# A change to a kernel

A Trainium2 kernel in raw Bass. Each change is traced through the code before it is run; then its result is given, and at the end why.

## The inputs

From the reference program:

~~~python
D_MODEL = 1024
BATCH = 1
SEQ = 128
DEPTH = 2
DEC_BATCH = 1
DEC_SEQ = 1024
PAST_LEN = 128
GRID_W = 64
HEAD_DIM = 64
H_ATTN = 6
KV_ATTN = 2
H_MLSTM = 4
H_NBHD = 6
D_FF = 4 * D_MODEL
Q_BLOCK = 128
MLSTM_CHUNK = 64
NA_ROWS = 8
NA_COLS = 16
ROPE_THETA = 10000.0
EPS = 1e-6
N_MOD = 6
W_ATTN = H_ATTN * HEAD_DIM
W_KV = KV_ATTN * HEAD_DIM
W_MLSTM = H_MLSTM * HEAD_DIM
W_NBHD = H_NBHD * HEAD_DIM
MIX_WIDTH = W_ATTN + W_MLSTM + W_NBHD
N_GATES = 4 * H_MLSTM
IN_SPLITS = (W_ATTN, W_KV, W_KV, W_MLSTM, W_MLSTM, W_MLSTM, W_MLSTM, N_GATES, W_NBHD, W_NBHD, W_NBHD)
IN_WIDTH = sum(IN_SPLITS)
kernel_name = "hybrid_diffusion_gqa_mlstm_natten_step"
~~~

The reference program's inputs, by name, type and shape:

~~~text
x_prompt: float32 [1, 128, 1024]
x_sample: float32 [1, 1024, 1024]
c: float32 [1, 1024]
cache_k_attn: float32 [1, 2, 128, 2, 64]
cache_v_attn: float32 [1, 2, 128, 2, 64]
cache_k_nbhd: float32 [1, 2, 128, 6, 64]
cache_v_nbhd: float32 [1, 2, 128, 6, 64]
state_mlstm_C: float32 [1, 2, 2, 4, 64, 64]
state_mlstm_n: float32 [1, 2, 2, 4, 64]
state_mlstm_m: float32 [1, 2, 2, 4]
c_ctx: float32 [1024]
w_ada: float32 [2, 1024, 6144]
b_ada: float32 [2, 6144]
g_pre_mix: float32 [2, 1024]
g_post_mix: float32 [2, 1024]
g_pre_ffn: float32 [2, 1024]
g_post_ffn: float32 [2, 1024]
w_in: float32 [2, 1024, 2832]
q_norm_attn: float32 [2, 64]
k_norm_attn: float32 [2, 64]
mlstm_gate_bias: float32 [2, 16]
mlstm_out_norm: float32 [2, 4, 64]
nbhd_rel_bias: float32 [2, 6, 15, 31]
w_out: float32 [2, 1024, 1024]
w_ffn_up: float32 [2, 1024, 4096]
w_ffn_down: float32 [2, 4096, 1024]
~~~

## The kernel

This version passes the check below. Parts that the changes do not touch are left out, as marked.

~~~python
from contextlib import ExitStack
import concourse.bass as bass
import concourse.mybir as mybir
import numpy as np
ALU = mybir.AluOpType
ACT = mybir.ActivationFunctionType
AX = mybir.AxisListType
F32 = mybir.dt.float32
F32R = mybir.dt.float32r
P = 128
D = 1024
KD = D // P
# ... lines 13 to 20 left out
HD = 64
# ... lines 22 to 62 left out
def shape_constants():
    f = np.float32
    ident = np.eye(P, dtype=f)
# ... lines 66 to 78 left out
    causal = np.zeros((P, 2, P), f)
    causal[:, 0] = np.where(s[:, None] <= s[None, :], 0, NEG)
    causal[:, 1] = np.where(s[:, None] >= s[None, :], 0, NEG)
    row_select = np.zeros((P, 2, 3, P), f)
    for part in range(2):
        for d in range(2):
            for a in range(3):
                row_select[6 * part + 3 * d + a, d, a] = -1
# ... lines 87 to 101 left out
    return {
        "ident": ident, "cos": cos.copy(), "sin": sin.copy(), "causal": causal,
        "outside": np.where(neighbourhood_tables()[1], 0, NEG).astype(f), "row_select": row_select,
# ... lines 105 to 108 left out
        self.eng, self.sem, self.n = eng, sem, 0
# ... lines 110 to 113 left out
def build(nc, I, O):
    sems = {}
    with ExitStack() as ctx:
        sem_stack = ExitStack()
        dve_step = act_step = pool_step = None
        def sem(name):
            if name not in sems:
                sems[name] = sem_stack.enter_context(nc.semaphore(name))
            return sems[name]
# ... lines 123 to 161 left out
        ident = sb("ident_sb", [P, P])
        causal = sb("causal_sb", [P, 2, P], ctx, F32R)
        row_select = sb("row_select_sb", [P, 2, 3, P], ctx, F32R)
        ident_r = sb("ident_rounded", [P, P], ctx, F32R)
# ... lines 166 to 202 left out
        causal_given = gate_flat[:, 2304:2304 + 2 * P].rearrange("p (d t) -> p d t", d=2)
        select_given = gate_flat[:, 2304 + 2 * P:2304 + 8 * P].rearrange("p (d a n) -> p d a n", d=2, a=3)
# ... lines 205 to 242 left out
        A_PIECES = [(OFF_A + 384,), (OFF_A + 512,)] + [(OFF_A + g * HD, OFF_A + (3 + g) * HD) for g in range(3)]
        B_PIECES = [(OFF_B + o,) for o in (256, 384, 512, 640, 0, 128)]
# ... lines 245 to 255 left out
        for l in range(DEPTH):
# ... lines 257 to 296 left out
            class Modulation:
                QUARTER = D // 4
# ... lines 299 to 317 left out
                def sem(self, name):
                    return sem(f"{self.tag}_{name}")
                def clear_rows(self, pool):
# ... lines 321 to 323 left out
                    pool.sem_inc(self.sem("rows_cleared"), 1)
                def load_rows(self, sp):
# ... lines 326 to 331 left out
                    for v in self.gates:
                        of, n = self.vectors[v]
                        for j in range(4):
                            part = I["g_post"][of:of + 1, n // 3, j * self.QUARTER:(j + 1) * self.QUARTER]
                            sp.dma_start(self.gpost[32 * j:32 * j + 2, n // 3, :], part.to_broadcast([2, self.QUARTER])).then_inc(self.sem("g_post_loaded"), 16)
# ... lines 337 to 356 left out
                def turn_row(self, pe, v):
# ... lines 358 to 360 left out
                    for m in range(2):
                        mm = pe.transpose(self.turned_at[:, m * P:(m + 1) * P], self.row[:, v % 2, m * P:(m + 1) * P], ident[:, :])
                    mm.then_inc(self.sem("turned"), 1)
                def take_row(self, act, v):
# ... lines 365 to 367 left out
                    elif v - 2 in self.gates:
# ... lines 369 to 437 left out
            def attention(tag, units, queries, n_turned, at, n_keys, counts):
# ... lines 439 to 474 left out
                def tensor(pe):
                    def turn_queries(p, i):
                        pe.wait_ge(out_done, p)
                        for m in range(3):
                            mm = pe.transpose(q_turned(p)[:, m, :], mix[:, i - 1, m * P:(m + 1) * P], ident[:, :])
                        mm.then_inc(sem("a_q_turned"), 1)
                    def scores(i):
                        if i == 0:
                            pe.wait_ge(sem("p_evicted"), counts["jobs"] - 1)
                            pe.wait_ge(sem("p_lowered"), counts["split"] - 1)
                            pe.wait_ge(sem("p_turned_copied"), counts["turns"])
                        elif i == 1:
                            pe.wait_ge(sem("p_evicted"), counts["jobs"])
# ... lines 488 to 499 left out
                    def turn(i):
                        pe.wait_ge(exp_done, i + 1)
                        for gi, e, n, a, b in units[i]["groups"]:
                            for k in range(a, b):
                                mm = pe.transpose(PTp(i, k, k + 1), P_sb[:, i % 2, k * P:(k + 1) * P], ident[:, :])
                            mm.then_inc(turned, 1)
                    def apply(p):
# ... lines 507 to 518 left out
                        pe.transpose(rden_p(p), spread[:, p % 2, :, :].rearrange("p j d -> p (j d)"), ident[:, :]).then_inc(rden_turned, 1)
                    scores(0)
                    scores(1)
                    for p in range(nu // 2):
# ... lines 523 to 529 left out
                        elif turned_after(p - 1):
# ... lines 531 to 606 left out
            def strip_attention(tag, units, own):
# ... lines 608 to 629 left out
                def tensor(pe):
# ... lines 631 to 642 left out
                    def turn(i):
# ... lines 644 to 646 left out
                        for k in range(units[i]["n"] // P):
                            mm = pe.transpose(PTp(i)[:, k * P:(k + 1) * P], P_sb[:, i % 4, k * P:(k + 1) * P], ident[:, :])
                        mm.then_inc(turned, 1)
                    def apply(p):
# ... lines 651 to 661 left out
                        pe.transpose(rden_p(p), spread[:, p % 2, :, :].rearrange("p j d -> p (j d)"), ident[:, :]).then_inc(rden_turned, 1)
# ... lines 663 to 719 left out
                        dve_step(dve.reciprocal(rden[:, s:s + 2], den[:, s:s + 2]))
                        if p >= 2:
                            dve.wait_ge(rden_turned, p - 1)
                        dve.tensor_copy(spread[:, p % 2, :, :], rden[:, s:s + 2].unsqueeze(2).to_broadcast([P, 2, HD])).then_inc(rden_spread, 1)
                    def output(p):
                        u = units[2 * p]
                        dve.wait_ge(rden_copied, p + 1)
                        a, b = out_p(p), rden_T[:, p % 2, :]
                        if u["table"] is not None:
                            a, b = (x.rearrange("p (r c) -> p r c", c=STRIP) for x in (a, b))
                        dve.tensor_tensor(u["out"], a, b, ALU.mult).then_inc(out_done, 1)
                    for i in range(4):
                        maximum(i)
                    for p in range(nu // 2):
                        copy(dve, 2 * p + 1)
                        spread_rden(p)
                        for i in (2 * p + 4, 2 * p + 5):
                            if i < nu:
                                maximum(i)
                        if p >= 1:
                            output(p - 1)
                    output(nu // 2 - 1)
                return tensor, scalar, vector
            def project_and_attend():
                pieces = PIECES
                NA, NB = len(A_PIECES), len(B_PIECES)
                jobs = [("piece", p, n) for p in range(NA) for n in range(3)] + [("gates", t, 0) for t in range(NT)]
# ... lines 747 to 752 stand in the diff
                AT_PROMPT_SCORES, AT_PROMPT_TURN, AT_PROMPT_APPLY = 59, 61, 63
                AT_QUERIES = (57, len(jobs) - 3, len(jobs) - 3, len(jobs) - 2, len(jobs) - 1)
                GATES_DONE = 3 * NA + NT
                staged = [q for q, (kind, p, n) in enumerate(jobs) if kind == "piece" and p < NA + NB]
                turned_jobs = [q for q, (kind, p, n) in enumerate(jobs) if kind == "piece" and p < NA + 4]
                C_FIRST = first_job[NA + NB]
                scaled = [NA + NB + c for c in range(9) if c % 3 == 2]
                split_jobs = [q for q, (kind, p, n) in enumerate(jobs) if kind == "piece" and p >= NA + NB and (p - NA - NB) % 3]
                turns, place_of = [], {}
                for q, (kind, p, n) in enumerate(jobs):
                    c = p - NA - NB
                    if q in turned_jobs:
                        turns.append((q + 1, "job", q))
                    elif kind == "piece" and c >= 0 and n == 2 and c % 3 == 0:
                        turns += [(q + 1, "rows", (c // 3, e)) for e in range(3)]
                    elif kind == "piece" and c >= 0 and n == 2 and c % 3 == 1:
                        turns.append((q + 1, "prompt", c // 3))
                for i, (_, what, x) in enumerate(turns):
                    place_of[what, x] = i
                AT_TURN, AT_ENDS, AT_LIMITS, AT_COLUMNS = 32, 34, 36, 41
                AT_LOG, AT_EXP, AT_SIGMOID = 30, 38, C_FIRST
                AT_CTX = (3, 6, 9)
                AT_KEYS = (46, 49, 52, 55)
                KEY_TILES = ((0, 1, 2), (3, 4, 5), (6, 7, 8), (CTX_SLOT,))
                TILES = [PROMPT] + list(range(LAT))
                with ExitStack() as own:
                    og_hi = sb("p_og_hi", [P, KD, 272], own, F32R)
# ... lines 780 to 804 left out
                    def piece(at, *shape):
# ... lines 806 to 809 left out
                    raw_, at = piece(0, NT, 16)
                    raw = raw_.rearrange("p (t g) -> p t g", t=NT)
                    e1_, at = piece(at, NT, 8)
                    e1 = e1_.rearrange("p (t h) -> p t h", t=NT)
                    gates_in, at = piece(at, 2, 2, 64)
                    IG, at = piece(at, P)
                    B_, at = piece(at, P)
                    A_, at = piece(at, P)
                    M_, at = piece(at, P)
                    WI, at = piece(at, P)
                    AE, at = piece(at, P)
                    EM, at = piece(at, P)
                    carry_limit, at = piece(at, P)
                    in_order_, at = piece(at, 4, P)
                    in_order = in_order_.rearrange("p (q s) -> p q s", q=4)
                    MT, at = piece(at, P)
                    ends, at = piece(at, 2)
                    ends_placed, at = piece(at, 2, NT)
                    spread_limit, at = piece(at, NT)
                    row_small, at = piece(at, 8)
                    limit, neg_last, dec = row_small[:, 0:1], row_small[:, 1:2], row_small[:, 2:3]
                    dec_placed, at = piece(at, 4, NT)
                    chunk_small, at = piece(at, 64)
# ... lines 833 to 853 left out
                    counts = {"jobs": len(jobs), "split": len(split_jobs), "turns": len(turns)}
# ... lines 855 to 881 left out
                    def first_loads(sp):
                        sp.dma_start(ident[:, :], I["ident"]).then_inc(sem("first_constants_loaded"), 16)
# ... lines 884 to 893 left out
                        for t, k in ((causal_given, "causal"), (select_given, "row_select"), (chunk_tables[:, :], "chunk_tables")):
                            sp.dma_start(t, I[k]).then_inc(sem("constants_loaded"), 16)
                        sp.wait_ge(sem("in_turned"), NT)
                    def first_tensor(pe):
                        pe.wait_ge(sem("first_constants_loaded"), 32)
                        pe.wait_ge(sem("cond_ready"), 1)
                        for t in range(NT):
                            pe.wait_ge(sem("in_normed"), t + 1)
                            if t >= 2:
                                pe.wait_ge(sem("in_copied_dve"), t - 1)
                                pe.wait_ge(sem("in_copied_act"), t - 1)
                            for k in range(KD):
                                mm = pe.transpose(x_turned(t, k // 4)[:, k % 4, :], x[:, t, k * P:(k + 1) * P], ident[:, :])
                            mm.then_inc(sem("in_turned"), 1)
                            if t >= 6:
                                mods.multiply_piece(pe, t - 6)
                        for v in range(2):
                            for k in range(KD):
                                if v * KD + k >= 3:
                                    mods.multiply_piece(pe, v * KD + k)
                                if v == 1 and k == 3:
                                    mods.turn_row(pe, 0)
                            mods.add_bias(pe, v)
                        mods.turn_row(pe, 1)
                    def first_scalar(act):
                        act.dma_start(condT[:, :, :], I["condT"]).then_inc(sem("cond_loaded"), 16)
                        act.wait_ge(sem("cond_loaded"), 16)
                        act.activation(cond_e[:, :, :], condT[:, :, 0:2], ACT.Exp, scale=-1.0).then_inc(sem("cond_exp"), 1)
                        act.wait_ge(sem("small_cleared"), 1)
                        for t in range(NT + 2):
                            if t < NT:
                                act.wait_ge(sem(f"in_x_loaded{t}"), 16)
                                act_step(act.activation(junk, x[:, t, :], ACT.Square, accum_out=ssq[:, t:t + 1]))
                                act.sem_inc(sem("in_squared"), 1)
                            if t >= 2:
                                act.wait_ge(sem("in_turned"), t - 1)
# ... lines 930 to 942 stand in the diff
                                    i = act.activation(src[:, a:z], src[:, a:z], ACT.Identity, bias=shift, scale=scale)
                            i.then_inc(sem("in_high"), 1)
                    def first_pool(pool):
                        pool_step(pool.memset(small[:, :], 0.0))
                        pool.sem_inc(sem("small_cleared"), 1)
                        pool_step(pool.memset(minus_half[:, :], -0.5))
                        pool_step(pool.memset(ones[:, :], 1.0))
                        mods.clear_rows(pool)
                        for t in range(NT):
                            pool.wait_ge(sem("in_squared"), t + 1)
                            pool_step(pool.tensor_scalar(rstd[:, t:t + 1], ssq[:, t:t + 1], 1.0 / D, EPS, ALU.mult, ALU.add))
                            pool.tensor_tensor(rstd[:, t:t + 1], rstd[:, t:t + 1], minus_half[:, 0:1], ALU.pow).then_inc(sem("in_rstd"), 1)
                    def first_vector(dve):
                        dve.wait_ge(sem("cond_exp"), 1)
                        dve_step(dve.tensor_scalar(cond_e[:, :, :], cond_e[:, :, :], 1.0, None, ALU.add))
                        dve_step(dve.reciprocal(cond_e[:, :, :], cond_e[:, :, :]))
                        dve.tensor_tensor(condT[:, :, 0:2], condT[:, :, 0:2], cond_e[:, :, :], ALU.mult).then_inc(sem("cond_ready"), 1)
                        for t in range(NT + 2):
                            if t < NT:
                                dve.wait_ge(sem("in_rstd"), t + 1)
                                dve.tensor_scalar(x[:, t, :], x[:, t, :], rstd[:, t:t + 1], None, ALU.mult).then_inc(sem("in_normed"), 1)
                            if t >= 2:
                                dve.wait_ge(sem("in_turned"), t - 1)
                                dve.tensor_copy(given_tile(t - 2, 0), x_turned(t - 2, 0)).then_inc(sem("in_copied_dve"), 1)
                        mods.take_turned_whole(dve, 0)
                        mods.take_turned_whole(dve, 1)
                        for n in range(3):
# ... lines 970 to 985 stand in the diff
                        return ps[:, 4 + i % 2, 0:CW]
                    def stage_of(q):
                        return stage[:, staged.index(q) % 4, :]
                    def keeps_columns(p):
                        return NA <= p < NA + 2 or NA + 4 <= p < NA + NB
                    def stage_stores_before(x):
                        return sum(1 for y in range(x % 4, x, 4) if keeps_columns(jobs[staged[y]][1]))
                    def in_strips(to, tokens, n):
                        latents = to[:, 0:LAT * P].rearrange("p (s r c) -> p r s c", r=ROWS, c=STRIP)[:, 6 * n:min(6 * n + 6, ROWS)]
                        n_lat = 384 if n < 2 else 256
                        parts = [(latents, tokens[:, 0:n_lat].rearrange("p (r s c) -> p r s c", s=LAT, c=STRIP))]
                        return parts + ([(to[:, LAT * P:TOK], tokens[:, 256:384])] if n == 2 else [])
                    with nc.Block() as block:
                        @block.sync
                        def _(sp):
                            def store_job(q):
                                p, n = jobs[q][1:]
                                cc, x = slice(n * CW, (n + 1) * CW), staged.index(q)
                                if keeps_columns(p):
                                    sp.wait_ge(sem("p_evicted"), q + 1)
                                    to = b_kT_dram[p - NA] if p < NA + 2 else b_qT_dram[p - NA - 4]
                                    sp.dma_start(to[:, cc], stage_of(q)).then_inc(sem(f"p_stage_stored{x % 4}"), 16)
                                if p < NA + 4:
                                    i = turned_jobs.index(q)
                                    sp.wait_ge(sem("p_turned_copied"), i + 1)
                                    to = (b_k_dram if p < NA + 2 else b_v_dram)[:, 3 * n:3 * n + 3, (p - NA) % 2 * P:(p - NA) % 2 * P + P]
                                    sp.dma_start(to, stage_t[:, i % 3, :].rearrange("t (a c) -> t a c", a=3)).then_inc(sem(f"p_turned_stored{i % 3}"), 16)
                            def store_piece(p):
                                if NA <= p < NA + NB:
                                    for n in range(3):
                                        store_job(first_job[p] + n)
                                elif p >= NA + NB:
                                    c = p - NA - NB
# ... lines 1019 to 1047 left out
                            for p in range(len(pieces)):
# ... lines 1049 to 1060 left out
                                if p == NA + NB + 6:
                                    sp.wait_ge(sem("b_output_gate"), NT)
                                    sp.dma_start(og_dram.rearrange("p (t n) -> p t n", t=NT), OG[:, :, 0:256]).then_inc(sem("p_og_stored"), 16)
                                if p == NA + NB + 2:
# ... lines 1065 to 1068 left out
                                    for d in range(2):
                                        sp.dma_start(O["new_m"][l, d], m_out[32 * d:32 * d + 4, PROMPT:NT]).then_inc(sem("p_rest_stored"), 16)
                                        for part, rows in enumerate((MT_high, MT_low)):
                                            sp.dma_start(stabiliser_dram[part, d].rearrange("t h s -> (t h) s"), rows[64 * d:64 * d + 36, :].bitcast(F32)).then_inc(sem("p_rest_stored"), 16)
# ... lines 1073 to 1076 left out
                            for s in range(4):
                                sp.wait_ge(sem(f"p_stage_stored{s}"), 16 * sum(1 for x, q in enumerate(staged) if x % 4 == s and keeps_columns(jobs[q][1])))
                            for s in range(3):
                                sp.wait_ge(sem(f"p_turned_stored{s}"), 16 * sum(1 for i in range(3 * NA, len(turned_jobs)) if i % 3 == s))
# ... lines 1081 to 1093 left out
                        def _(pe):
# ... lines 1095 to 1122 left out
                            def turn(i, what, x):
# ... lines 1124 to 1128 left out
                                elif what == "rows":
                                    pair, e = x
                                    c = 3 * pair
                                    pe.wait_ge(sem("p_evicted"), last_job[NA + NB + c] + 1)
# ... lines 1133 to 1136 left out
                                for m, block_ in enumerate(blocks):
                                    mm = pe.transpose(turned_to(i)[:, m * P:(m + 1) * P], block_, ident[:, :])
                                mm.then_inc(sem("p_turned"), 1)
                            def turn_context(pair):
# ... lines 1141 to 1144 left out
                                pe.transpose(ps[:, 6, 0:P], ctx_k[:, pair, :], ident[:, :]).then_inc(sem("c_ctx_turned"), 1)
                            def turn_keys(e):
                                if e >= 2:
                                    pe.wait_ge(sem("a_keys_low"), e - 1)
                                elif e == 0:
# ... lines 1150 to 1152 left out
                                for m, t in enumerate(KEY_TILES[e]):
                                    a = a_ctx_k if t == CTX_SLOT else mix[:, t, 384:512]
                                    mm = pe.transpose(ps[:, 6 + e % 2, m * P:(m + 1) * P], a, ident[:, :])
                                mm.then_inc(sem("a_keys_turned"), 1)
                            def turn_gates():
                                pe.wait_ge(sem("b_gates_ready"), 1)
                                for i in range(2):
                                    mm = pe.transpose(ps[:, 6, i * P:(i + 1) * P], gates_in[:, i * P:(i + 1) * P], ident[:, :])
# ... lines 1161 to 1167 left out
                            def turn_columns():
                                pe.wait_ge(sem("b_rows_ready"), 1)
                                for q in range(4):
                                    pe.transpose(ps[:, 6, q * P:(q + 1) * P], in_order[:, q, :], ident[:, :])
# ... lines 1172 to 1176 left out
                            def turn_queries(i):
# ... lines 1178 to 1181 left out
                                elif i <= 2:
                                    pe.wait_ge(sem("prompt_out_done"), 1)
                                for m in range(3):
                                    mm = pe.transpose(ps[:, 6 + i % 2, m * P:(m + 1) * P], mix[:, TILES[i], m * P:(m + 1) * P], ident[:, :])
# ... lines 1186 to 1195 left out
                            def prompt_turn():
                                pe.wait_ge(sem("prompt_exp_done"), 1)
                                for u in range(6):
                                    mm = pe.transpose(prompt_S(u), prompt_P[:, u, :], ident[:, :])
                                mm.then_inc(sem("prompt_probs_turned"), 1)
                            def prompt_apply():
# ... lines 1202 to 1206 left out
                                for g_ in range(3):
                                    mm = pe.transpose(prompt_bank(1)[:, g_, :], prompt_spread[:, g_, :, :].rearrange("p j d -> p (j d)"), ident[:, :])
# ... lines 1209 to 1211 left out
                            for q, (kind, p, n) in enumerate(jobs):
# ... lines 1213 to 1225 left out
                                elif q == AT_ENDS:
                                    gather_ends()
                                elif q == AT_LIMITS:
                                    spread_limits()
                                elif q == AT_COLUMNS:
# ... lines 1231 to 1233 left out
                                elif q == AT_PROMPT_TURN:
                                    prompt_turn()
                                elif q == AT_PROMPT_APPLY:
# ... lines 1237 to 1242 left out
                        def _(act):
                            def piece_high(p):
                                if p >= 3:
                                    act.wait_ge(sem(f"p_loaded{p % 3}"), 16 * projection_loads(p))
                                elif l == 0:
# ... lines 1248 to 1253 left out
                            def evict(q, kind, p, n):
# ... lines 1255 to 1257 left out
                                elif p < NA + NB:
# ... lines 1259 to 1263 left out
                                    act.mul(stage_of(q), bank(q, CW), SCALE if NA <= p < NA + 2 else 1.0).then_inc(sem("p_evicted"), 1)
                                else:
                                    c = p - NA - NB
# ... lines 1267 to 1269 left out
                                    elif n == 0 and c == 0:
                                        for x in range(4):
                                            act.wait_ge(sem(f"p_stage_stored{x}"), 16 * sum(1 for y, j in enumerate(staged) if y % 4 == x and keeps_columns(jobs[j][1])))
                                        for x in range(3):
                                            act.wait_ge(sem(f"p_turned_stored{x}"), 16 * sum(1 for i in range(3 * NA, len(turned_jobs)) if i % 3 == x))
                                    elif n == 0:
# ... lines 1276 to 1284 left out
                            def take_turned(i, what, x):
# ... lines 1286 to 1297 left out
                                _, p, n = jobs[x]
                                tiles = slice(3 * n, 3 * n + 3)
                                if p == 0:
                                    to = mix[:, tiles, 384:512]
                                elif p == 1:
                                    if l == 0 and n == 0:
                                        act.wait_ge(sem("constants_rounded"), 1)
                                    to = a_V[:, tiles, :]
                                elif p < NA:
                                    to = mix[:, tiles, (p - 2) * P:(p - 1) * P]
                                else:
                                    before = sum(1 for y in range(3 * NA, i) if y % 3 == i % 3)
                                    if before:
                                        act.wait_ge(sem(f"p_turned_stored{i % 3}"), 16 * before)
                                    to = stage_t[:, i % 3, :].rearrange("t (a c) -> t a c", a=3)
                                act.copy(to, rows).then_inc(sem("p_turned_copied"), 1)
                            def keys_high(e):
                                act.wait_ge(sem("a_keys_turned"), e + 1)
                                n = len(KEY_TILES[e]) * P
                                at = KEY_TILES[e][0] * P
                                high_parts(act, ps[:, 6 + e % 2, 0:n], k=a_KH[:, :, at:at + n]).then_inc(sem("a_keys_high"), 1)
                            def queries_high(i):
                                act.wait_ge(sem("a_q_turned"), i + 1)
                                high_parts(act, ps[:, 6 + i % 2, 0:384].rearrange("p (m n) -> p m n", m=3), q=queries(i)).then_inc(sem("a_q_high"), 1)
                            def gates_high():
                                act.wait_ge(sem("og_loaded"), 16)
                                act.copy(og_hi[:, :, :], og_raw).then_inc(sem("og_hi"), 1)
                            if l == 0:
                                first_scalar(act)
# ... lines 1327 to 1344 stand in the diff
                                    if at == q:
                                        take_turned(i, what, x)
                                if q in AT_CTX:
                                    pair = AT_CTX.index(q)
                                    act.wait_ge(sem("c_ctx_turned"), pair + 1)
                                    act.copy(ctx_hi[:, pair, :], ps[:, 6, 0:P]).then_inc(sem("c_ctx_high"), 1)
                                if q in AT_KEYS:
                                    keys_high(AT_KEYS.index(q))
                                for i, at in enumerate(AT_QUERIES):
                                    if at == q:
                                        if i:
                                            act.wait_ge(sem("p_projected"), LO0_FREE)
                                        queries_high(i)
                                if q == AT_PROMPT_SCORES:
                                    act.wait_ge(sem("prompt_max_ready"), 1)
                                    act.wait_ge(sem("b_columns_copied"), 1)
                                    for u in range(6):
                                        a = act.activation(prompt_P[:, u, :], prompt_S(u), ACT.Exp, bias=prompt_nmax[:, u:u + 1],
                                                           accum_out=prompt_den[:, u:u + 1])
                                    a.then_inc(sem("prompt_exp_done"), 1)
                                elif q == AT_PROMPT_TURN:
                                    act.wait_ge(sem("prompt_probs_turned"), 1)
                                    act.copy(prompt_PT[:, 0:3, :], prompt_bank(0)).then_inc(sem("prompt_probsT_copied_act"), 1)
                                elif q == AT_PROMPT_APPLY:
                                    act.wait_ge(sem("prompt_applied"), 1)
                                    act.copy(prompt_rden_T, prompt_bank(1)).then_inc(sem("prompt_rden_copied"), 1)
                                if q == AT_LOG:
                                    act.wait_ge(sem("b_gate_abs"), 1)
                                    act_step(act.activation(e1, e1, ACT.Exp, scale=-1.0))
                                    act.activation(e1, e1, ACT.Ln, bias=1.0).then_inc(sem("b_gate_ln"), 1)
                                elif q == AT_EXP:
                                    act.wait_ge(sem("b_arguments"), 1)
                                    act.activation(WI, M_, ACT.Exp, scale=-1.0, bias=limit)
                                    act.activation(AE, A_, ACT.Exp, bias=neg_last)
                                    act.activation(EM, EM, ACT.Exp)
                                    act.activation(dec, dec, ACT.Exp).then_inc(sem("b_exponentials"), 1)
                                elif AT_SIGMOID <= q < AT_SIGMOID + NT:
                                    t = q - AT_SIGMOID
                                    act.activation(OG[:, t, 0:256], OG[:, t, 0:256], ACT.Exp, scale=-1.0).then_inc(sem("b_sigmoid_exp"), 1)
                            attend_scalar(act)
                        @block.gpsimd
                        def _(pool):
                            def piece_low(p):
                                pool.wait_ge(sem("piece_hi"), p + 1)
                                if p >= 2:
                                    pool.wait_ge(sem("p_projected"), last_job[p - 2] + 1)
                                pool.tensor_tensor(w_lo[:, p % 2, :], w_raw[:, p % 3, :], w_hi[:, p % 2, :].bitcast(F32), ALU.subtract).then_inc(sem("piece_lo"), 1)
                            def scale_query(p):
                                pool.wait_ge(sem(f"p_loaded{p % 3}"), 16 * projection_loads(p))
                                slot = w_raw[:, p % 3, :]
                                pool_step(pool.tensor_scalar(slot, slot, SCALE, None, ALU.mult))
# ... lines 1396 to 1403 stand in the diff
                            pool_step(pool.memset(gates_in, 0.0))
# ... lines 1405 to 1411 stand in the diff
                                if 2 <= t < LAT + 2:
                                    u = t - 2
                                    if u >= 2:
                                        pool.wait_ge(sem("a_rotated"), u - 1)
                                    pool.wait_ge(sem("a_normed"), u + 1)
                                    pool.tensor_tensor(r1[:, u % 2, :].rearrange("p (h d) -> p h d", d=HD), mix[:, u, 0:512].rearrange("p (h d) -> p h d", d=HD),
                                                       cos[:, u:u + 1, :].to_broadcast([P, 8, HD]), ALU.mult).then_inc(sem("a_cosines_applied"), 1)
                                if t < NT:
                                    pool.wait_ge(sem("p_turned_copied"), 3 * NA - 2 + t // 3)
                                    if t >= 2:
                                        pool.wait_ge(sem("a_squares_summed"), t - 1)
                                    pool.tensor_tensor(sq[:, t % 2, :], mix[:, t, 0:512], mix[:, t, 0:512], ALU.mult).then_inc(sem("a_squared"), 1)
                                if 1 <= t <= NT:
                                    u = t - 1
                                    pool.wait_ge(sem("a_squares_summed"), t)
                                    pool_step(pool.tensor_scalar(rs[:, u, :], ss[:, u, :], 1.0 / HD, EPS, ALU.mult, ALU.add))
                                    pool.tensor_tensor(rs[:, u, :], rs[:, u, :], minus_half[:, 0:8], ALU.pow).then_inc(sem("a_rstd"), 1)
                                if t == NT - 2:
                                    piece_low(NA + 2)
                            for p in range(NA + 3, len(pieces)):
                                if p + 1 in scaled:
                                    scale_query(p + 1)
                                piece_low(p)
                                if p == NA + NB + 4:
                                    pool.wait_ge(sem("piece_lo"), p + 1)
                                    pool.wait_ge(sem("a_rotated"), NT)
                                    clear_low(pool, a_KL)
                                    pool.sem_inc(sem("a_low_cleared"), 1)
# ... lines 1440 to 1443 left out
                            pool.sem_inc(sem("prompt_out_copied"), 1)
# ... lines 1445 to 1449 left out
                        def _(dve):
# ... lines 1451 to 1455 left out
                            def norm_and_rotate(t):
# ... lines 1457 to 1462 left out
                                if t == PROMPT:
                                    dve.sem_inc(sem("a_rotated"), 1)
                                    return
                                q16 = HD // 4
                                for part in range(2):
                                    src = Z.rearrange("p (h f s d) -> p h f s d", f=2, s=2, d=q16)[:, :, :, 1 - part, :]
                                    dst = r2.rearrange("p (h f s d) -> p h f s d", f=2, s=2, d=q16)[:, :, :, part, :]
                                    tab = sin[:, t:t + 1, :].rearrange("p a (f s d) -> p a f s d", f=2, s=2)[:, :, :, part, :]
# ... lines 1471 to 1473 left out
                                dve.sem_inc(sem("a_rotated"), 1)
# ... lines 1475 to 1490 left out
                            dve.sem_inc(sem("b_gate_abs"), 1)
# ... lines 1492 to 1500 left out
                            dve.sem_inc(sem("b_gates_ready"), 1)
# ... lines 1502 to 1512 left out
                            dve.sem_inc(sem("b_ends_ready"), 1)
# ... lines 1514 to 1520 left out
                            dve.sem_inc(sem("b_limits_ready"), 1)
# ... lines 1522 to 1529 left out
                            dve.sem_inc(sem("b_arguments"), 1)
# ... lines 1531 to 1536 left out
                            dve.sem_inc(sem("b_stabiliser_done"), 1)
# ... lines 1538 to 1542 left out
                            dve.sem_inc(sem("b_rows_ready"), 1)
# ... lines 1544 to 1553 left out
                            dve.sem_inc(sem("b_columns_copied"), 1)
                            def lower(q):
                                _, p, n = jobs[q]
                                c = p - NA - NB
# ... lines 1558 to 1565 left out
                            def output_gate(t):
# ... lines 1567 to 1571 left out
                                dve.sem_inc(sem("b_output_gate"), 1)
                            for q in range(C_FIRST, len(jobs)):
# ... lines 1574 to 1587 left out
                                elif q == AT_PROMPT_TURN:
# ... lines 1589 to 1593 left out
                                elif q == AT_PROMPT_APPLY:
# ... lines 1595 to 1601 left out
            def mixer_c():
                with ExitStack() as own:
# ... lines 1604 to 1626 left out
                    with nc.Block() as block:
# ... lines 1628 to 1631 left out
                        def _(pool):
                            clear_low(pool, c_sets[1][2])
                            pool.sem_inc(sem("c_low_cleared"), 1)
# ... lines 1635 to 1641 left out
                            pool.sem_inc(sem("m_rows_cleared"), 1)
                            pool.wait_ge(out_done, 18)
                            pool_step(pool.memset(b_state, 0.0))
                            pool.sem_inc(sem("b_state_cleared"), 1)
# ... lines 1646 to 1672 left out
            def mixer_b():
                with ExitStack() as own:
# ... lines 1675 to 1704 left out
                    with nc.Block() as block:
                        @block.tensor
                        def _(pe):
                            def scores(i):
# ... lines 1709 to 1717 left out
                                pe.matmul(ps[:, 2, :].rearrange("p (h t) -> p h t", h=4), ident_r[:, :], causal[:, d:d + 1, :].to_broadcast([P, 4, P]), start=True, stop=False)
                                pe.matmul(ps[:, 2, :], row_select[:, d, t // 3, :], m_rows[:, t % 3, :], start=False, stop=True).then_inc(sem("b_masked"), 1)
# ... lines 1720 to 1767 left out
                        def _(act):
                            def square_sums(i):
# ... lines 1770 to 1774 left out
                                for h in range(4):
                                    part = slice(h * HD, (h + 1) * HD)
                                    a = act.activation(squares[:, n % 2, part], mix_b[:, t, part], ACT.Square, accum_out=ss[:, t, h:h + 1])
                                a.then_inc(sem("b_out_summed"), 1)
                            for i, (d, t, c) in enumerate(work):
# ... lines 1780 to 1795 left out
                                elif q == 0 and v - 1 in mods.columns:
# ... lines 1797 to 1904 left out
            def tail():
# ... lines 1906 to 1941 left out
                with ExitStack() as own:
# ... lines 1943 to 1962 left out
                    with nc.Block() as block:
                        @block.sync
                        def _(sp):
# ... lines 1966 to 1976 left out
                            def load_piece(i):
# ... lines 1978 to 1985 left out
                                elif up_at(i) is not None:
# ... lines 1987 to 2017 left out
                        def _(pe):
                            def turn_b(t):
                                if t >= 2:
                                    pe.wait_ge(sem("mix_lo"), t - 1)
                                for k in range(2):
                                    mm = pe.transpose(turned_b(t)[:, k, :], mix_b[:, t, k * P:(k + 1) * P], ident[:, :])
                                mm.then_inc(sem("mix_b_turned"), 1)
                            def turn(u, r):
# ... lines 2026 to 2028 left out
                                elif u == 0:
                                    pe.wait_ge(sem("mix_lo"), NT)
                                elif u < 3 and r == 0:
                                    pe.wait_ge(sem("modulated0"), u)
                                elif u < 3 or r == 0:
# ... lines 2034 to 2036 left out
                                for k in range(4 * r, 4 * r + 4):
                                    mm = pe.transpose(turned_to(u, r, k), y[:, u % 3, k * P:(k + 1) * P], ident[:, :])
# ... lines 2039 to 2092 left out
                            def last_down():
# ... lines 2094 to 2107 left out
                                pe.sem_inc(sem("piece_done"), 2)
# ... lines 2109 to 2125 left out
                        def _(act):
# ... lines 2127 to 2146 left out
                            def take_sums(u):
# ... lines 2148 to 2154 left out
                                elif e >= 1:
                                    act.wait_ge(sem("x_new"), u - 2)
                                act.copy(y[:, i, 0:512], ps[:, 2 * i, :]).then_inc(sem("sum_taken0"), 1)
                            def squares_y(u):
# ... lines 2159 to 2161 left out
                                act.sem_inc(sem("y_squares"), 1)
                            def squares_x(u):
                                act.wait_ge(sem("x_new"), u + 1)
                                act_step(act.activation(junk, x[:, u % 3, :], ACT.Square, accum_out=ssq2[:, u:u + 1]))
                                act.sem_inc(sem("x_squares"), 1)
# ... lines 2167 to 2207 left out
                        def _(pool):
                            def piece_low(i):
                                pool.wait_ge(sem("piece_hi"), i + 1)
                                if i >= 3:
                                    pool.wait_ge(sem("piece_done"), i - 2)
                                pool.tensor_tensor(w_lo[:, i % 3, :], raw[:, i % 3, :], w_hi[:, i % 3, :].bitcast(F32), ALU.subtract).then_inc(sem("piece_lo"), 1)
# ... lines 2214 to 2217 left out
                            piece_low(0)
                            piece_low(1)
                            for s in range(STEPS):
                                if s + 2 < N_PIECES:
                                    piece_low(s + 2)
# ... lines 2223 to 2356 left out
~~~

## The check

Each version is built for the chip and then run in the instruction-level simulator with its race detector on. The run must end, and the outputs must be finite and agree with the reference within bounds. A version can fail by a data race, a semaphore race, a deadlock, NaN or inf, wrong values, a read of memory that it has not written, or a refusal by the build. The simulator fills memory that was never written with NaN and refuses most reads of bytes that still belong to an earlier tile. The race detector takes semaphore waits and drains, with what follows from them, as order. Queue order serves between TensorE's matmuls and transposes, except in the row-tile case below; on another engine it does not order a compute instruction's write after an earlier compute instruction's read, whatever the distance. It also counts as data races, when nothing orders them, two engines on one PSUM bank and 32-partition quadrant, reads included; two matmuls from different row tiles of one tiling mode into one bank and quadrant; and two Pool instructions in which different Q7 cores both read or both write the same 16 partitions, the cores being counted from each operand's start partition. A wait on an engine's compute instruction covers its earlier compute instructions. Most reads of SBUF or PSUM bytes last written under another tensor's name are refused, padding included.

## Change 1, to the kernel above

~~~diff
--- before.py
+++ after.py
@@ -747,6 +747,8 @@
                 jobs += [("piece", p, n) for p in range(NA, len(pieces) - 2) for n in range(3)]
                 KEY_PIECE, QUERY_PIECE = len(pieces) - 2, len(pieces) - 1
                 jobs += [("piece", p, n) for p, n in ((KEY_PIECE, 0), (KEY_PIECE, 1), (QUERY_PIECE, 0), (QUERY_PIECE, 1), (KEY_PIECE, 2), (QUERY_PIECE, 2))]
+                if l == 0:
+                    jobs[0:6] = [("piece", p, n) for n in range(3) for p in range(2)]
                 first_job = [jobs.index(("piece", p, 0)) for p in range(len(pieces))]
                 last_job = [jobs.index(("piece", p, 2)) for p in range(len(pieces))]
                 LO0_FREE = jobs.index(("piece", QUERY_PIECE, 0)) + 1
@@ -930,13 +932,13 @@
                                 act.copy(given_tile(t - 2, 1), x_turned(t - 2, 1)).then_inc(sem("in_copied_act"), 1)
                         mods.take_row(act, 0)
                         mods.take_row(act, 1)
-                    def first_high(act, n):
-                        for k in range(KD):
+                    def first_high(act, n, part):
+                        for k in range(4 * part, 4 * part + 4):
                             src = given(n)[:, k, :]
                             for a, z, c in streams(n):
                                 scale, shift = modT[:, 1, k, c:c + 1], modT[:, 0, k, c:c + 1]
                                 i = act.activation(hi[:, k, n * CW + a:n * CW + z], src[:, a:z], ACT.Identity, bias=shift, scale=scale)
-                            if k % 4 == 3:
+                            if k % 2:
                                 act_step(i)
                                 for a, z, c in streams(n):
                                     scale, shift = modT[:, 1, k, c:c + 1], modT[:, 0, k, c:c + 1]
@@ -970,16 +972,17 @@
                             for k in range(KD):
                                 src = given(n)[:, k, :]
                                 dve.wait_ge(sem("in_high"), n * KD + k + 1)
-                                if k % 4 < 3:
+                                if k % 2 == 0:
                                     for a, z, c in streams(n):
                                         i = dve.tensor_scalar(src[:, a:z], src[:, a:z], modT[:, 1, k, c:c + 1], modT[:, 0, k, c:c + 1], ALU.mult, ALU.add)
                                     dve_step(i)
                                 dve.tensor_tensor(lo(n)[:, k, :], src, hi[:, k, n * CW:(n + 1) * CW].bitcast(F32), ALU.subtract).then_inc(sem("in_low"), 1)
-                        dve.wait_ge(sem("constants_loaded"), 3 * 16)
-                        dve_step(dve.tensor_copy(ident_r[:, :], ident[:, :]))
-                        dve_step(dve.tensor_copy(causal[:, :, :], causal_given))
-                        dve_step(dve.tensor_copy(row_select[:, :, :, :], select_given))
-                        dve.sem_inc(sem("constants_rounded"), 1)
+                            if n == 1:
+                                dve.wait_ge(sem("constants_loaded"), 3 * 16)
+                                dve_step(dve.tensor_copy(ident_r[:, :], ident[:, :]))
+                                dve_step(dve.tensor_copy(causal[:, :, :], causal_given))
+                                dve_step(dve.tensor_copy(row_select[:, :, :, :], select_given))
+                                dve.sem_inc(sem("constants_rounded"), 1)
                     def bank(q, n):
                         return ps[:, q % 4, 0:n]
                     def turned_to(i):
@@ -1327,18 +1330,18 @@
                             piece_high(0)
                             if l == 0:
                                 act.wait_ge(mods.sem("turned_taken"), 2)
-                                first_high(act, 0)
+                                first_high(act, 0, 0)
                             piece_high(1)
                             if l == 0:
-                                first_high(act, 1)
+                                first_high(act, 0, 1)
                             else:
                                 gates_high()
                             for q, (kind, p, n) in enumerate(jobs):
+                                if l == 0 and q < 4:
+                                    first_high(act, 1 + q // 2, q % 2)
+                                elif l == 0 and q == 6:
+                                    gates_high()
                                 evict(q, kind, p, n)
-                                if l == 0 and q == 0:
-                                    first_high(act, 2)
-                                elif l == 0 and q == 3:
-                                    gates_high()
                                 if kind == "piece" and n == 2 and p + 2 < len(pieces):
                                     piece_high(p + 2)
                                 for i, (at, what, x) in enumerate(turns):
@@ -1396,8 +1399,9 @@
                                 pool.sem_inc(sem("p_w_scaled"), 1)
                             if l == 0:
                                 first_pool(pool)
-                            piece_low(0)
-                            piece_low(1)
+                            before_gates = 4 if l == 0 else 2
+                            for p in range(before_gates):
+                                piece_low(p)
                             pool.wait_ge(sem("og_hi"), 1)
                             pool_step(pool.tensor_tensor(og_lo[:, :, :], og_raw, og_hi[:, :, :].bitcast(F32), ALU.subtract))
                             pool.sem_inc(sem("og_lo"), 1)
@@ -1405,7 +1409,7 @@
                             pool_step(pool.memset(chunk_small, 0.0))
                             pool_step(pool.memset(carry_limit, 1e38))
                             pool.sem_inc(sem("b_gates_cleared"), 1)
-                            for p in range(2, NA + 2):
+                            for p in range(before_gates, NA + 2):
                                 piece_low(p)
                             pool.wait_ge(sem("a_rotary_loaded"), 32)
                             for t in range(NT + 2):
~~~

### Trace

1. The diff, hunk by hunk.
 - Jobs: for l == 0, entries 0 to 5 become (0,0),(1,0),(0,1),(1,1),(0,2),(1,2) as (piece, n). `first_job`, `last_job`, `staged`, `turned_jobs` and `turns` derive from them.
 - `first_high(act, n, part)`: half a group each, with ACT rewriting `src` for odd k. Touches `hi`, `given(n)`, `in_high`.
 - `first_vector`: DVE rewrites `src` for even k. Constant rounding moves to after n == 1. Touches `ident_r`, `causal`, `row_select`, `constants_rounded`.
 - ACT main: `first_high` halves at q = 0..3 before `evict`; `gates_high` at q == 6.
 - Pool: four `piece_low` calls before the `og_hi` wait when l == 0; the later range starts at 4.

2. Job tables. With NA = 5 (two pieces plus three), jobs 0 to 14 are the A pieces. New `first_job[0]` = 0 and `first_job[1]` = 1; `last_job[0]` = 4 and `last_job[1]` = 5. Jobs 6 to 14 keep their places, so `first_job[2]` = 6 and `last_job[2]` = 8. `GATES_DONE` = 3 * NA + NT and every AT_ constant is 30 or more, except `AT_CTX = (3, 6, 9)`, which uses its own `ctx_hi` and bank 6. The slice assignment replaces six entries by six, so the length is kept and l = 1 is untouched.

3. Are all parts of `hi` produced once and in order? The prologue runs (0,0) and (0,1). The loop gives n = 1 + q // 2 and part = q % 2: (1,0), (1,1), (2,0), (2,1) for q = 0..3. One `i.then_inc(sem("in_high"), 1)` per k gives 24 in total, in k order. DVE waits `n * KD + k + 1`: 1 first, 13 for n=1, k=4, and 24 last. The sequences agree.

4. Who rewrites `src`? For odd k, ACT writes `hi`, passes `act_step(i)`, then writes `src`, and the increment is on that last write. DVE then skips its own affine step and subtracts. For even k, ACT's increment follows its reads of `src`; DVE waits, writes `src`, steps, and subtracts. `if k % 2` on one side and `if k % 2 == 0` on the other cover each k exactly once, so neither a double nor a missing affine arises.

5. Can ACT and PE wait on each other? At q = 0 ACT runs (1,0), then evicts job 0, which needs group 0 lowered: `in_high` 8 was reached in the prologue. At q = 1 it runs (1,1), taking `in_high` to 16, then evicts (1,0), which needs the same `hi` group 0. At q = 2 it runs (2,0), and evicts (0,1), which needs 16. At q = 3 it runs (2,1), so 24 is reached before (0,2) at q = 4. No eviction depends on a half that ACT issues later.

6. The wait `if l == 0 and n == 0: act.wait_ge(sem("constants_rounded"), 1)` belongs to p == 1. Job (1,0) is now q = 1, so its turn has at = 2 and is taken in ACT's trip 2, before (2,1) is issued. Would DVE have incremented? It now rounds after n == 1, which needs `in_high` 16, already reached in trip 1, and `constants_loaded` 48, whose DMAs are issued in `first_loads`. Left in its old place the rounding would have needed 24; the move closes this cycle.

7. What does that wait protect? The pieces from `raw_` to `chunk_small` sum to 144+72+256+896+128+512+128+2+18+9+8+36+64 = 2273, and the constants sit at 2304 onward in `gate_flat`. `a_V` is the only target guarded by the rounding, consistent with it lying over the given constants; its allocation is left out. All three copies pass `dve_step` before `sem_inc`, so constant reads finish first. The semaphore used to imply also that group 2 was lowered. Whether an `a_V` or `mix` write needed that depends on the location of `given`, a left-out line.

8. Weight slots. `piece_high(2)` is called after evict at q = 4, since job (0,2) is there. It rewrites `w_hi` slot 0, read by jobs 0, 2 and 4; evicting job 4 requires job 4 to be projected. `piece_high(3)` follows q = 5, after jobs 1, 3 and 5. On Pool, `piece_low(2)` waits `p_projected` 5 and `piece_low(3)` waits 6, matching slots 0 and 1 of `w_lo`. These values cover the interleaved uses.

9. Pool before `og_hi`. `piece_low(2)` and `piece_low(3)` need `piece_hi` 3 and 4, issued by ACT at q = 4 and 5. `gates_high` is at q == 6, before evict(6), so it does not depend on `piece_low(4)`. PE's job 6 needs piece 2, already lowered without the gates. `piece_high(4)` comes after q = 8. No cycle appears. `piece_low` then runs from 4 to NA + 1 = 6, none skipped or repeated; for l = 1, `before_gates` = 2 restores the old order.

10. Does `og_raw` overlap the cleared pieces? `og_lo` still passes `pool_step` before `memset(gates_in)` and the others. Gate jobs begin at 15, after `gates_high` at 6. Its load only has a later consumer now; the SP issue point is left out.

11. Turns and stage slots. `turns` is appended in q order; `take_turned` reads `_, p, n = jobs[x]`, so (1,0) goes to `a_V` tiles 0 to 2 and (0,1) to `mix` tiles 3 to 5. Pool's squares wait `3 * NA - 2 + t // 3` = 13 upwards, which still means turns of piece 4. `stage_of(q)` indexes by position, unchanged. Bank q % 4 and turned bank 4 + i % 2 also stay positional.

12. PE's wait on `in_low` is left out. A condition on p and n serves the new order; one on q < 3 would leave (0,2) at q = 4 unguarded. The printed lines do not show which.

13. Weighing. Printed counts, parity split and slot waits all agree, and the likeliest hang is closed by the moved rounding. The riskiest new access is the `a_V` write in trip 2, closed by `constants_rounded` after `dve_step`. The remaining risk is a data race through an unseen alias or an unseen `in_low` condition. The forecast is that the version passes.

Verdict before the run: it passes the check (chance of passing: 75 in 100).

### Result

The version passed the check. It also gave the right result on a Trainium2 chip.

## Why change 1 passed

A near version deadlocked:

~~~text
DeadlockException: Deadlock detected!
simulate(): machine quiescent with 53 timeline(s) still parked — deadlock:
  core 0 I-146: parked on SemWait { wait: SyncWait { sync_type: semaphore, id: 147, ant_name: Some("piece_lo"), wait_mode: sem_ge_imm, wait_value: Some(3), wait_reg: None }, receive_overhead_ns: 0 }
  core 0 I-4300: parked on SemWait { wait: SyncWait { sync_type: semaphore, id: 218, ant_name: Some("constants_rounded"), wait_mode: sem_ge_imm, wait_value: Some(1), wait_reg: None }, receive_overhead_ns: 8 }
[cut]
~~~

From that version to this one:

~~~diff
--- before.py
+++ after.py
@@ -978,9 +978,10 @@
                                     dve_step(i)
                                 dve.tensor_tensor(lo(n)[:, k, :], src, hi[:, k, n * CW:(n + 1) * CW].bitcast(F32), ALU.subtract).then_inc(sem("in_low"), 1)
-                        dve.wait_ge(sem("constants_loaded"), 3 * 16)
-                        dve_step(dve.tensor_copy(ident_r[:, :], ident[:, :]))
-                        dve_step(dve.tensor_copy(causal[:, :, :], causal_given))
-                        dve_step(dve.tensor_copy(row_select[:, :, :, :], select_given))
-                        dve.sem_inc(sem("constants_rounded"), 1)
+                            if n == 1:
+                                dve.wait_ge(sem("constants_loaded"), 3 * 16)
+                                dve_step(dve.tensor_copy(ident_r[:, :], ident[:, :]))
+                                dve_step(dve.tensor_copy(causal[:, :, :], causal_given))
+                                dve_step(dve.tensor_copy(row_select[:, :, :, :], select_given))
+                                dve.sem_inc(sem("constants_rounded"), 1)
                     def bank(q, n):
                         return ps[:, q % 4, 0:n]
@@ -1399,6 +1400,7 @@
                             if l == 0:
                                 first_pool(pool)
-                            piece_low(0)
-                            piece_low(1)
+                            before_gates = 4 if l == 0 else 2
+                            for p in range(before_gates):
+                                piece_low(p)
                             pool.wait_ge(sem("og_hi"), 1)
                             pool_step(pool.tensor_tensor(og_lo[:, :, :], og_raw, og_hi[:, :, :].bitcast(F32), ALU.subtract))
@@ -1408,5 +1410,5 @@
                             pool_step(pool.memset(carry_limit, 1e38))
                             pool.sem_inc(sem("b_gates_cleared"), 1)
-                            for p in range(2, NA + 2):
+                            for p in range(before_gates, NA + 2):
                                 piece_low(p)
                             pool.wait_ge(sem("a_rotary_loaded"), 32)
~~~

The risk is a cycle between ACT and DVE. With the interleaved order, job 1 is `("piece", 1, 0)`, so its turn has `at` 2. In trip 2 ACT runs `first_high(act, 2, 0)`, evicts job 2, then meets `act.wait_ge(sem("constants_rounded"), 1)`. By then `in_high` is 8 + 8 + 4 = 20; the last four come from `first_high(act, 2, 1)` in trip 3.

Here the rounding stands under `if n == 1:`, so DVE needs only `in_high` 16, reached in trip 1, and `constants_loaded` 48. The wait can then be met. The Pool lines that also differ raise neither `in_high` nor `constants_rounded`, so they cannot clear this cycle.

The near version rounds after all three groups. DVE stops at n = 2, k = 4, which needs `in_high` 21, while ACT is parked on `constants_rounded`, value 1, as I-4300 shows. The other half, DVE's wait for 21, is not in the printed lines of the message; it follows from the code. I-146, parked on `piece_lo` 3, is likely downstream: `piece_high(2)` comes only in trip 4, after its evict. The message does not name its engine.

The deciding rule comes from the code: a queue stuck on a wait cannot issue its later increments. In the kernel before the change job 1 was `("piece", 0, 1)`; job 3 was the first of piece 1, and `first_high(act, 2)` had already run in trip 0.

The trace in hindsight. The forecast was right. Step 6 decided it: it places the `a_V` turn in trip 2, before the second half of group 2, and compares `in_high` 16 with 24. The near version's parked `constants_rounded` wait agrees. Step 7's 2273 recounts correctly, as do the `p_projected` values 5 and 6 in step 8.

Step 7 on where `given` lies, step 10 on the load of `og_raw`, and step 12 on the `in_low` wait rested on left-out lines. The passing run settles these for the checker.

To carry over. When jobs are reordered and a producer's work is split between trips of the same queue, find each wait that now comes earlier and count the increments the signalling engine needs first. None of them may stand behind that wait.
